# A change to a kernel

A Trainium2 kernel in Tile. Each change is traced through the code before it is run; then its result is given, and at the end why.

## The inputs

From the reference program:

~~~python
D_MODEL = 1024
BATCH = 1
SEQ = 256
DEPTH = 2
GRID_W = 64
CTX_LEN = 256
HEAD_DIM = 64
D_MIX = D_MODEL
D_RWKV = D_MIX // 2
D_CONV = D_MIX // 4
D_FOURIER = D_MIX - D_RWKV - D_CONV
N_RWKV_HEADS = D_RWKV // HEAD_DIM
N_CONV_GROUPS = D_CONV // HEAD_DIM
N_FOURIER_GROUPS = D_FOURIER // HEAD_DIM
D_DECAY_LORA = 64
D_AAA_LORA = 64
D_GATE_LORA = 128
D_FF = 2816
N_EXPERTS = 8
TOP_K = 2
D_FF_EXPERT = 3584
N_DENSE = (DEPTH + 1) // 2
N_MOE = DEPTH // 2
NORM_EPS = 1e-6
GN_EPS = 64e-5
POS_BASE = 10000.0
COL_SIZES = (D_RWKV, D_RWKV, D_DECAY_LORA, D_DECAY_LORA, D_AAA_LORA, D_AAA_LORA, D_RWKV, D_GATE_LORA,
             D_CONV, D_CONV, D_CONV, D_FOURIER)
D_STATE_COLS = 2 * D_RWKV + 2 * D_DECAY_LORA + 2 * D_AAA_LORA
D_IN = 4 * D_RWKV // 2 * 1 + D_RWKV + 2 * D_DECAY_LORA + 2 * D_AAA_LORA + D_GATE_LORA + 3 * D_CONV + D_FOURIER
kernel_name = "hybrid_rwkv7_shortconv_fourier_moe_dit"
_first_inputs = setup_inputs
_narrow_inputs = setup_inputs
~~~

The reference program's inputs, by name, type and shape:

~~~text
x: float32 [1, 256, 1024]
c: float32 [1, 1024]
ctx: float32 [1, 256, 1024]
c_ctx: float32 [1024]
ada_w: float32 [2, 1024, 6144]
ada_b: float32 [2, 6144]
norm_g: float32 [2, 4, 1024]
w_in: float32 [2, 1024, 2944]
w_out: float32 [2, 1024, 1024]
rwkv_mu: float32 [2, 2, 3, 512]
rwkv_mu_w: float32 [2, 2, 64]
rwkv_mu_a: float32 [2, 2, 64]
rwkv_w0: float32 [2, 2, 512]
rwkv_w2: float32 [2, 2, 64, 512]
rwkv_a0: float32 [2, 2, 512]
rwkv_a2: float32 [2, 2, 64, 512]
rwkv_g2: float32 [2, 128, 512]
rwkv_k_k: float32 [2, 512]
rwkv_k_a: float32 [2, 512]
rwkv_r_k: float32 [2, 8, 64]
rwkv_gn_w: float32 [2, 512]
rwkv_gn_b: float32 [2, 512]
conv_w: float32 [2, 3, 256]
ffn_w_gate: float32 [1, 1024, 2816]
ffn_w_up: float32 [1, 1024, 2816]
ffn_w_down: float32 [1, 2816, 1024]
router_w: float32 [1, 1024, 8]
router_b: float32 [1, 8]
moe_w_gate: float32 [1, 8, 1024, 3584]
moe_w_up: float32 [1, 8, 1024, 3584]
moe_w_down: float32 [1, 8, 3584, 1024]
~~~

## The kernel

This version passes the check below. Parts that the changes do not touch are left out, as marked.

~~~python
import math
from contextlib import ExitStack
import numpy as np
import concourse.bass as bass
import concourse.tile as tile
from concourse import mybir
F32 = mybir.dt.float32
F32R = mybir.dt.float32r
I32 = mybir.dt.int32
AF = mybir.ActivationFunctionType
OP = mybir.AluOpType
AX = mybir.AxisListType
PSUM = bass.MemoryType.PSUM
D = 1024
S = 256
NH = 8
HD = 64
DIN = 2944
DFF = 2816
NE = 8
DFE = 3584
EPS = 1e-6
GN_EPS = 64e-5
KAPPA = math.exp(-0.5)
# ... lines 25 to 55 left out
    def ax(n):
        an = (np.arange(n, dtype=f)[:, None] * omega[None]).astype(f).astype(np.float64)
        return np.concatenate([np.sin(an), np.cos(an)], -1).astype(f)
# ... lines 59 to 68 left out
class K:
    def __init__(self, nc, tc, A, out, dbg=None, stop=None):
        self.nc, self.tc, self.A, self.out = nc, tc, A, out
        self.dbg = dbg or {}
        self.stop = stop
        self.n = 0
        self.xs = None
    def mark(self, label):
        if not hasattr(self, "marks"):
            self.marks = []
        self.marks.append((self.nc.next_id(), label))
    def nm(self, s):
        self.n += 1
        return f"{s}_{self.n}"
    def pool(self, name, side="left", bufs=1):
        return self.tc.tile_pool(name=name, bufs=bufs, side=side, reuse_waits="tile")
    def ps(self, name="ps", tag="ch"):
        return self.psum.tile([128, 512], F32, name=self.nm(name), tag=tag, bufs={"ps": 1, "ch": 2, "sc": 2, "iv": 2, "fl": 1}[tag])
    def T(self, pool, shape, tag, dt=F32, bufs=None):
        return pool.tile(shape, dt, name=self.nm(tag), tag=tag, bufs=bufs)
    def split(self, hi, lo, src):
        self.nc.scalar.activation(hi, src, AF.Copy)
        self.nc.vector.tensor_tensor(lo, src, hi.bitcast(F32), op=OP.subtract)
    def mm3(self, ps, lh, ll, rh, rl, first, last):
        mm = self.nc.tensor.matmul
        mm(ps, lhsT=lh, rhs=rh, start=first, stop=False)
        mm(ps, lhsT=lh, rhs=rl, start=False, stop=False)
        mm(ps, lhsT=ll, rhs=rh, start=False, stop=last)
    def mm(self, ps, l, r, start=True, stop=True):
        i=self.nc.tensor.matmul(ps, lhsT=l, rhs=r, start=start, stop=stop)
        if not hasattr(self, "Ks"): self.Ks={}
        self.Ks[getattr(i,'name',None) or getattr(getattr(i,'ins',None),'name',None) or str(i)]=(l.shape[0],l.shape[-1],r.shape[-1])
    def tr(self, ps, src, n=128):
        self.nc.tensor.transpose(ps, src, self.ident[0:n, 0:n])
    def dump(self, name, ap):
        if name in self.dbg:
            self.nc.sync.dma_start(self.dbg[name], ap)
    def go(self):
        with ExitStack() as st:
            self.st = st
            self.const = st.enter_context(self.pool("const"))
            self.dram = st.enter_context(self.tc.tile_pool(name="dram", bufs=1, space=bass.MemoryType.DRAM))
            self.psp = ExitStack()
            self.psum = self.psp.enter_context(self.tc.tile_pool(name="psum", bufs=4, space=PSUM, reuse_waits="tile"))
            self.start()
            self.ard = self.dram.tile([2, 3, 128, 512], F32, name="ard")
# ... lines 115 to 118 left out
    def chk(self, name):
        return self.stop == name
    def start(self):
        nc, A = self.nc, self.A
        c = {}
        for name, shape in (("ident", [128, 128]), ("mask", [128, 128]), ("cent", [128, 128]), ("half", [128, 2]),
                            ("rows", [128, 256])):
            t = self.const.tile(shape, F32, name="k_" + name)
# ... lines 127 to 130 left out
        self.ada = self.const.tile([128, 8, 32], F32, name="ada")
# ... lines 132 to 142 left out
    def load_x(self, l, xs, tmp):
        nc, A = self.nc, self.A
        for t in range(2):
            nc.sync.dma_start(xs[0][:, t], A["ctx"][0, 128 * t:128 * t + 128])
            nc.sync.dma_start(xs[1][:, t], A["x"][0, 128 * t:128 * t + 128])
        pos = self.T(tmp, [128, 2, D], "pos")
        nc.scalar.dma_start(pos, A["c_pos"].rearrange("(t p) d -> p t d", p=128))
        nc.vector.tensor_tensor(xs[1], xs[1], pos, op=OP.add)
    def params(self, l):
        nc, A = self.nc, self.A
        pr = self.const.tile([68, 128], F32, name=f"pr{l}", tag="pr")
        d = nc.gpsimd.dma_start
        d(pr[0:24], A["rwkv_mu"][l].rearrange("d q (p n) -> (d q p) n", n=128))
        d(pr[24:32], A["rwkv_w0"][l].rearrange("d (p n) -> (d p) n", n=128))
        d(pr[32:40], A["rwkv_a0"][l].rearrange("d (p n) -> (d p) n", n=128))
        d(pr[40:44], A["rwkv_k_k"][l].rearrange("(p n) -> p n", n=128))
        d(pr[44:48], A["rwkv_k_a"][l].rearrange("(p n) -> p n", n=128))
        d(pr[48:52], A["rwkv_r_k"][l].rearrange("(p h) n -> p (h n)", h=2))
        d(pr[52:56], A["rwkv_gn_w"][l].rearrange("(p n) -> p n", n=128))
        d(pr[56:60], A["rwkv_gn_b"][l].rearrange("(p n) -> p n", n=128))
        d(pr[60:66], A["conv_w"][l].rearrange("t (p n) -> (t p) n", n=128))
        d(pr[66:67], A["rwkv_mu_w"][l].rearrange("d n -> (d n)").unsqueeze(0))
        d(pr[67:68], A["rwkv_mu_a"][l].rearrange("d n -> (d n)").unsqueeze(0))
        p = self.ps()
        self.tr(p[:, 0:68], pr, 68)
        P = self.const.tile([128, 68], F32, name=f"P{l}", tag="P")
        nc.vector.tensor_copy(P, p[:, 0:68])
        Q = self.const.tile([128, 68], F32, name=f"Q{l}", tag="Q")
        nc.vector.tensor_scalar(Q, P, -1.0, 1.0, op0=OP.mult, op1=OP.add)
        R = self.const.tile([128, 68], F32, name=f"R{l}", tag="R")
        nc.vector.tensor_scalar(R, P, 2.0, None, op0=OP.mult)
        H = self.const.tile([128, 68], F32, name=f"H{l}", tag="H")
        nc.vector.tensor_scalar(H, P, 0.5, None, op0=OP.mult)
        G = self.const.tile([128, 68], F32, name=f"G{l}", tag="G")
        nc.vector.tensor_scalar(G, P, -0.5, 1.0, op0=OP.mult, op1=OP.add)
        self.P, self.Q, self.R, self.H, self.G = P, Q, R, H, G
        lp = self.lp
        self.reset = lp.tile([128, 512], F32, name=f"reset{l}", tag="reset")
        d(self.reset, A["c_reset"])
        self.w2 = lp.tile([128, 512], F32, name=f"w2_{l}", tag="w2")
        d(self.w2, A["rwkv_w2"][l].rearrange("d r c -> (d r) c"))
        self.a2 = lp.tile([128, 512], F32, name=f"a2_{l}", tag="a2")
        d(self.a2, A["rwkv_a2"][l].rearrange("d r c -> (d r) c"))
        with self.pool(f"wts{l}", "right") as tmp:
            blk = self.T(tmp, [128, 128], "blk")
            d(blk, A["c_ones2"])
            head = self.T(tmp, [40, 512], "head")
            d(head[0:8], A["c_head"])
            d(head[32:40], A["c_head"])
            self.rones = lp.tile([128, 4, 128], F32, name=f"rones{l}", tag="rones")
            self.ksum = lp.tile([128, 4, 2], F32, name=f"ksum{l}", tag="ksum")
            for p in range(4):
                nc.vector.tensor_scalar(self.rones[:, p], blk, P[:, 48 + p:49 + p], None, op0=OP.mult)
                nc.vector.tensor_scalar(self.ksum[:, p], self.c["half"], P[:, 40 + p:41 + p], P[:, 40 + p:41 + p], op0=OP.mult, op1=OP.mult)
            hb = lp.tile([40, 512], F32, name=f"hb{l}", tag="hb")
            self.hb = []
            for r, name in ((0, "rwkv_k_k"), (32, "rwkv_gn_w")):
                t = hb[r:r + 8]
                d(t, A[name][l:l + 1].to_broadcast([8, 512]))
                nc.vector.tensor_tensor(t, t, head[r:r + 8], op=OP.mult)
                self.hb.append(t)
    def adaln(self, l, g, pool, nb, keep=False):
        self.mark(f'ada{l}{g}')
        nc, A = self.nc, self.A
        p = self.ps("ada", "fl")
        def rows(tag, fill, one):
            t = self.T(pool, [128, 512], tag, bufs=None if keep else nb)
            nc.gpsimd.memset(t, fill)
            for s in range(2):
                one(t, s)
            return t
        def bias():
            t = rows("br" if keep else "wa", 0.0, lambda t, s: nc.gpsimd.dma_start(t[s::32], A["ada_b"][l, 2048 * g:2048 * g + 2048].rearrange("(j n) -> j n", n=512)))
            if g != 1:
                h = slice(64, 128) if g == 0 else slice(0, 64)
                nc.gpsimd.tensor_scalar(t[h], t[h], 1.0, 0.0, op0=OP.add, op1=OP.add)
            return t
        def weight(t, s):
            for i, j in (((0, 2),), ((1, 0),), ((2, 0), (3, 2)))[g]:
                nc.gpsimd.dma_start(t[32 * j + s:32 * j + s + 33:32], A["norm_g"][l, i].rearrange("(j n) -> j n", n=512))
        if keep:
            br, ng = bias(), rows("ng", 1.0, weight)
        for k in range(8):
            for j in range(4):
                w = self.T(pool, [128, 512], "wa", bufs=nb)
                c0 = 2048 * g + 512 * j
                nc.sync.dma_start(w, A["ada_w"][l, 128 * k:128 * k + 128, c0:c0 + 512])
                self.mm(p[32 * j:32 * j + 32], self.ada[:, k, :], w, k == 0, k == 7)
                yield
        if not keep:
            br = bias()
        out = self.T(pool, [128, 512], "ao") if keep else br
        nc.vector.tensor_tensor(out, p, br, op=OP.add)
        if keep:
            nc.vector.tensor_tensor(out, out, ng, op=OP.mult)
            self.ar0 = out
        else:
            nc.gpsimd.tensor_tensor(out, out, rows("wa", 1.0, weight), op=OP.mult)
            nc.gpsimd.dma_start(self.ard[l, g], out)
    def mods(self, pool, l, g):
        t = self.T(pool, [128, 512], "mods", bufs=2)
        self.nc.sync.dma_start(t, self.ard[l, g])
        return t
    def mod_cols(self, name, ar, j0):
        nc = self.nc
        t = self.const.tile([128, 2, 4, 2], F32, name=self.nm(name), tag=name)
        p = self.ps()
        for m in range(4):
            self.tr(p[:, 128 * m:128 * m + 128], ar[:, 128 * m:128 * m + 128])
        v = p.rearrange("p (m j r) -> p j m r", m=4, r=32)
        nc.vector.tensor_copy(t, v[:, j0:j0 + 2, :, 0:2])
        return t.rearrange("p h m s -> p (h m) s")
    def row_bcast(self, pool, tag, ar, j0, s):
        nc = self.nc
        t = self.T(pool, [128, D], tag)
        for h in range(2):
            j = j0 + h
            p = self.ps()
            self.mm(p, self.c["rows"][32 * j:32 * j + 32, 128 * s:128 * s + 128], ar[32 * j:32 * j + 32])
            nc.scalar.activation(t[:, 512 * h:512 * h + 512], p, AF.Copy)
        return t
    def rstd(self, pool, ss, n, eps, tag):
        nc = self.nc
        t = self.T(pool, list(ss.shape), tag)
        nc.vector.tensor_scalar(t, ss, 1.0 / n, eps, op0=OP.mult, op1=OP.add)
        nc.scalar.activation(t, t, AF.Sqrt)
        nc.vector.reciprocal(t, t)
        return t
    def norm_x(self, pool, xs, tts, in_place=False):
        nc = self.nc
        ss = self.T(pool, [128, 4], "ss")
        for t in tts:
            junk = self.T(pool, [128, D], "junk")
            nc.scalar.activation(junk, xs[t // 2][:, t % 2], AF.Square, accum_out=ss[:, t:t + 1])
        r = self.rstd(pool, ss[:, tts[0]:tts[-1] + 1], D, EPS, "rs")
        xn = None if in_place else self.T(pool, [128, 4, D], "xn")
        for i, t in enumerate(tts):
            x = xs[t // 2][:, t % 2]
            nc.vector.tensor_scalar(x if in_place else xn[:, t], x, r[:, i:i + 1], None, op0=OP.mult)
        return xn
    def x_T(self, pool, xs, fill):
        self.norm_x(pool, xs, [0, 1, 2, 3], True)
        xT = self.T(pool, [128, 8, 512], "xT")
        for k in range(8):
            p = self.ps("xT")
            for t in range(4):
                self.tr(p[:, 128 * t:128 * t + 128], xs[t // 2][:, t % 2, 128 * k:128 * k + 128])
            if k % 2:
                self.nc.scalar.activation(xT[:, k], p, AF.Copy)
            else:
                self.nc.vector.tensor_copy(xT[:, k], p)
            next(fill)
            next(fill)
        return xT
    def norm_T(self, pool, xs, his, los, sc, sh, tts, xT=None):
        nc = self.nc
        if xT is None:
            xn = self.norm_x(pool, xs, tts)
        for k in range(8):
            if xT is None:
                p = self.ps("xT")
                for t in tts:
                    self.tr(p[:, 128 * t:128 * t + 128], xn[:, t, 128 * k:128 * k + 128])
            else:
                p = xT[:, k]
            h = self.T(pool, [128, 512], "h", bufs=2)
            for s in sorted({t // 2 for t in tts}):
                c = slice(256 * s, 256 * s + 256)
                hi, lo = his[s][:, k], los[s][:, k]
                nc.scalar.activation(hi, p[:, c], AF.Identity, scale=sc[:, k, s:s + 1], bias=sh[:, k, s:s + 1])
                nc.vector.tensor_scalar(h[:, c], p[:, c], sc[:, k, s:s + 1], sh[:, k, s:s + 1], op0=OP.mult, op1=OP.add)
                nc.vector.tensor_tensor(lo, h[:, c], hi.bitcast(F32), op=OP.subtract)
    def layer(self, l):
        nc, A = self.nc, self.A
        last = l == 1
        with ExitStack() as st:
            self.lp = st.enter_context(self.pool(f"lp{l}"))
            yp = st.enter_context(self.pool(f"y{l}"))
            self.acc = [self.T(yp, [128, 4, 256], f"acc{s}") if s or not last else None for s in range(2)]
            rs = ExitStack()
            self.fp = rs.enter_context(self.pool(f"fl{l}"))
            self.zd = self.dram.tile([23, 128, 2, 258], F32, name=f"zd{l}", tag="zd", bufs=2)
            self.yd = self.dram.tile([128, 2, 5, 256], F32, name=f"yd{l}", tag="yd", bufs=2)
            self.yr = self.dram.tile([128, 2, D], F32, name=f"yr{l}", tag="yr", bufs=2)
            hl = [self.T(self.fp, [128, 8, 256], n, F32R) for n in ("hi", "lo")]
            with self.pool(f"hc{l}", "right") as hp:
                hc = [self.T(hp, [128, 8, 256], n, F32R) for n in ("hi", "lo")]
                with self.pool(f"nrm{l}", "right") as tmp:
                    if l == 0:
                        xs = [self.T(tmp, [128, 2, D], f"x{s}") for s in range(2)]
                        self.load_x(l, xs, tmp)
                        mods = self.adaln(l, 0, tmp, 12, keep=True)
                        xT = self.x_T(tmp, xs, mods)
                        for _ in mods:
                            pass
                        ar = self.ar0
                    else:
                        xs, xT = self.xs, None
                        self.xd = self.dram.tile([128, 2, D], F32, name="xd")
                        nc.scalar.dma_start(self.xd, xs[1])
                        ar = self.mods(tmp, l, 0)
                    sh1 = self.mod_cols("sh1", ar, 0)
                    sc1 = self.mod_cols("sc1", ar, 2)
                    self.norm_T(tmp, xs, [hc[0], hl[0]], [hc[1], hl[1]], sc1, sh1, [0, 1, 2, 3], xT)
                self.pre = rs.enter_context(self.pool(f"pre{l}"))
                self.params(l)
                self.in_proj(l, 0, hp, *hc, range(10 if last else 23), 8, ("fl", "ch", "ch"), 3, 2)
            if last:
                self.xp.close()
            with self.pool(f"rw{l}", "right") as rw:
                self.rw = rw
                self.rwkv_all(l, last, lambda: self.in_proj(l, 1, self.fp, *hl, range(23), 4, ("fl",), 2, 2))
            rs.close()
            if self.chk(f"y{l}"):
                return True
            self.xp = ExitStack()
            xl = self.xp.enter_context(self.pool("xl", "right"))
            self.xs = [None if last else self.T(xl, [128, 2, D], "xc"), self.T(xl, [128, 2, D], "xl")]
            if last:
                nc.scalar.dma_start(self.xs[1], self.xd)
            with self.pool(f"out{l}", "right") as op:
                y = [None if last else self.T(op, [128, 2, D], "y0"), self.T(op, [128, 2, D], "y1")]
                if not last:
                    self.load_x(l, self.xs, op)
                    nc.scalar.dma_start(y[0], self.yr)
# ... lines 368 to 371 left out
        if self.chk(f"xa{l}"):
            return self.leave()
        if not last:
            self.ffn(l)
            self.dumpx(f"xb{l}")
            if self.chk(f"xb{l}"):
# ... lines 378 to 381 left out
    def leave(self):
        self.xp.close()
        return True
    def dumpx(self, name):
        if name in self.dbg:
            for s in range(2):
                self.nc.sync.dma_start(self.dbg[name][:, 2 * s:2 * s + 2], self.xs[s])
    def in_proj(self, l, s, pool, hi, lo, ms, nk, tags, nf, nw):
        self.mark(f'inp{s}')
        nc, A = self.nc, self.A
        for i, m in enumerate(ms):
            w = self.T(pool, [128, 8, 128], "wf", bufs=nf)
            nc.sync.dma_start(w, A["w_in"][l, :, 128 * m:128 * m + 128].rearrange("(k p) n -> p k n", p=128))
            p = self.ps("z", tags[i % len(tags)])
            for k0 in range(0, 8, nk):
                wh = self.T(pool, [128, nk, 128], "wh", F32R, nw)
                wl = self.T(pool, [128, nk, 128], "wl", F32R, nw)
                self.split(wh, wl, w[:, k0:k0 + nk])
                for k in range(nk):
                    self.mm3(p[:, 0:256], wh[:, k], wl[:, k], hi[:, k0 + k], lo[:, k0 + k], k0 + k == 0, k0 + k == 7)
            z = self.T(pool, [128, 258], "u", bufs=2)
            nc.gpsimd.memset(z[:, 0:258:257], 0.0)
            nc.scalar.activation(z[:, 1:257], p[:, 0:256], AF.Copy)
            nc.scalar.dma_start(self.zd[m, :, s], z)
    def mix(self, s, pool):
        self.mark(f'mix{s}')
        nc, A, zd, yd = self.nc, self.A, self.zd, self.yd
        V, GP, P = nc.vector, nc.gpsimd, self.P
        dft64 = self.T(pool, [128, 256], "wf", bufs=2)
        nc.sync.dma_start(dft64, A["c_dft64"])
        dft = self.T(pool, [128, 2, 2, 256], "wf", bufs=2)
        for i in range(2):
            nc.sync.dma_start(dft[:, i], A["c_dft256"][i].rearrange("(k p) n -> p k n", p=128))
        f = self.T(pool, [128, 2, 256], "u", bufs=2)
        nc.sync.dma_start(f, zd[21:23, :, s, 1:257].rearrange("m p n -> p m n"))
        gs = []
        for tt in range(2):
            p = self.ps("f1", "fl")
            for b in range(2):
                self.mm(p[:, 256 * b:256 * b + 256], f[:, b, 128 * tt:128 * tt + 128], dft64)
            g = self.T(pool, [128, 2, 2, 128], "wh", bufs=2)
            nc.scalar.activation(g.rearrange("p a b c -> p (a b c)"), p, AF.Copy)
            gs.append(g)
        p = self.ps("f2", "fl")
        for b in range(2):
            i = 0
            for tt in range(2):
                for q in range(2):
                    self.mm(p[:, 256 * b:256 * b + 256], gs[tt][:, b, q], dft[:, q, tt], i == 0, i == 3)
                    i += 1
        f = self.T(pool, [128, 2, 256], "u", bufs=2)
        nc.scalar.activation(f, p.rearrange("p (b n) -> p b n", b=2), AF.Copy)
        nc.scalar.dma_start(yd[:, s, 2:4], f)
        rows, n = (1, 256) if s == 0 else (4, 64)
        for b in range(2):
            h = self.T(pool, [128, 2, 256], "wl", bufs=2)
            for i in range(2):
                nc.sync.dma_start(h[:, i], zd[15 + 4 * i + b, :, s, 1:257])
            g = self.T(pool, [128, 2, 256], "u", bufs=2)
            nc.sync.dma_start(g[:, 0], zd[17 + b, :, s, 1:257])
            GP.tensor_tensor(h[:, 0], h[:, 0], h[:, 1], op=OP.mult)
            hv = h[:, 0].rearrange("p (r n) -> p r n", n=n)
            y = h[:, 1].rearrange("p (r n) -> p r n", n=n)
            w = lambda t: P[:, 60 + 2 * t + b:61 + 2 * t + b]
            V.tensor_scalar(y, hv, w(1), None, op0=OP.mult)
            V.scalar_tensor_tensor(y[:, :, 1:n], hv[:, :, 0:n - 1], w(0), y[:, :, 1:n], op0=OP.mult, op1=OP.add)
            V.scalar_tensor_tensor(y[:, :, 0:n - 1], hv[:, :, 1:n], w(2), y[:, :, 0:n - 1], op0=OP.mult, op1=OP.add)
            GP.tensor_tensor(g[:, 1], h[:, 1], g[:, 0], op=OP.mult)
            nc.gpsimd.dma_start(yd[:, s, b], g[:, 1])
        g = self.T(pool, [128, 256], "u", bufs=2)
        nc.sync.dma_start(g, zd[14, :, s, 1:257])
        nc.scalar.activation(g, g, AF.Tanh, scale=0.5)
        GP.tensor_scalar(g, g, 0.5, 0.5, op0=OP.mult, op1=OP.add)
        nc.gpsimd.dma_start(yd[:, s, 4], g)
    def rwkv_all(self, l, last, in_proj):
        self.Sst = None
        want = [not last, True]
        todo = [(s, g) for s in range(2) for g in range(2)]
        def prep(i):
            s, g = todo[i]
            self.keys(s, g)
            return [self.prelim(s, g, d, want[s]) for d in range(2)]
        def ada(*gs):
            for q in gs:
                for _ in self.adaln(*q, self.pre, 2):
                    pass
        pr = {0: prep(0)}
        sc = {0: self.scores(pr[0], want[0])}
        pr[1] = prep(1)
        for i in range(4):
            s, g = todo[i]
            if i < 3:
                sc[i + 1] = self.scores(pr[i + 1], want[todo[i + 1][0]])
            self.scan(want[s], s, g, pr[i], sc[i])
            if i == 0:
                in_proj()
            if i < 2:
                pr[i + 2] = prep(i + 2)
            if i == 0:
                ada(*([(1, 1)] if last else [(0, 1), (0, 2)]))
            if i == 1:
                if not last:
                    self.mix(0, self.fp)
                    self.out_proj(l, 0, self.fp, None, ("fl", "ps"), 2)
                self.mix(1, self.fp)
                ada((1, 2) if last else (1, 0))
    def tmp(self, a=4):
        return self.T(self.pre, [128, a, 512 // a], "t", bufs=6)
    def region(self, g, d):
        return slice(128 * g, 128 * g + 128) if d == 0 else slice(128 * (1 - g), 128 * (1 - g) + 128)
    def rd(self, ap, d):
        return ap if d == 0 else ap[..., ::-1]
    def window(self, s, g, d, m, n, tag, pt=slice(0, 128), bufs=2):
        t0 = self.region(g, d).start
        w = self.T(self.pre, [128, n, 130], tag, bufs=bufs)
        self.nc.sync.dma_start(w[pt], self.zd[m:m + n, pt, s, t0:t0 + 130].rearrange("m p n -> p m n"))
        return w
    def lerp(self, out, w, i, d, pt=slice(0, 128)):
        tmp = self.T(self.pre, [128, 128], "ltmp", bufs=2)
        self.nc.scalar.activation(tmp[pt], w[pt, 1:129], AF.Copy, scale=self.Q[pt, i:i + 1])
        self.nc.vector.scalar_tensor_tensor(self.rd(out, d), w[pt, 2 * d:2 * d + 128], self.P[pt, i:i + 1], tmp[pt],
                                            op0=OP.mult, op1=OP.add)
    def keys(self, s, g):
        self.mark(f'keys{s}{g}')
        nc, pre = self.nc, self.pre
        self.xk = {}
        pn = self.ps("kn", "ps")
        for d in range(2):
            w = self.window(s, g, d, 0, 4, "win")
            k = self.T(pre, [128, 4, 128], "xk", bufs=2)
            for p in range(4):
                self.lerp(k[:, p], w[:, p], 12 * d + p, d)
            self.xk[d] = k
            sq = self.tmp()
            nc.scalar.activation(sq, k, AF.Square)
            for p in range(4):
                c = 8 * d + 2 * p
                self.mm(pn[:, c:c + 2], sq[:, p], self.ksum[:, p])
        ss = self.T(pre, [128, 16], "kss")
        nc.vector.tensor_scalar(ss, pn[:, 0:16], 1e-24, None, op0=OP.max)
        ri = self.T(pre, [40, 2, 128], "kri", bufs=2)[0:8]
        self.rsqrt_rows(ss, ri, "ps")
        self.kri = [ri[:, d] for d in range(2)]
    def rsqrt_rows(self, ss, ri, tag):
        nc = self.nc
        nc.scalar.activation(ss, ss, AF.Sqrt)
        nc.vector.reciprocal(ss, ss)
        p = self.ps("rt", tag)
        n = ri.shape[1]
        for i in range(n):
            self.tr(p[0:8, 128 * i:128 * i + 128], ss[:, 8 * i:8 * i + 8])
        nc.scalar.activation(ri, p[0:8, 0:128 * n].rearrange("p (a b) -> p a b", b=128), AF.Copy)
    def head_bcast(self, ri, w, tag):
        p = self.ps("bc", tag)
        for q in range(4):
            self.mm(p[:, 128 * q:128 * q + 128], w[:, 128 * q:128 * q + 128], ri)
        return p.rearrange("p (a b) -> p a b", a=4)
    def prelim(self, s, g, d, want):
        self.mark(f'prel{s}{g}{d}')
        nc, pre = self.nc, self.pre
        P, H, G = self.P, self.H, self.G
        V, GP = nc.vector, nc.gpsimd
        col = lambda t, i: t[:, i:i + 1]
        half = slice(64 * d, 64 * d + 64)
        wwa = self.window(s, g, d, 8, 2, "winw", half)
        wv = self.window(s, g, d, 4, 4, "win")
        tw = self.T(pre, [128, 128], "tw")
        self.lerp(tw[half], wwa[:, 0], 66, d, half)
        nc.scalar.activation(tw[half], tw[half], AF.Tanh)
        ta = self.T(pre, [128, 128], "ta")
        self.lerp(ta[half], wwa[:, 1], 67, d, half)
        sg = self.tmp()
# ... lines 554 to 568 left out
        nc.scalar.activation(di, cum, AF.Exp, scale=KAPPA)
# ... lines 570 to 573 left out
        V.tensor_tensor(kn, k, self.head_bcast(self.kri[d], self.hb[0], "ps"), op=OP.mult)
# ... lines 575 to 606 left out
            else:
                tb = self.tmp()
                V.tensor_tensor(tb, pv, xv, op=OP.mult)
                GP.tensor_tensor(reg, tb, reg, op=OP.add)
        return dict(ar=ar, bk=bk, xv=xv, dc=dc)
    def scores(self, prep, want):
        self.mark('scores')
        nc, rw = self.nc, self.rw
        n = 128 if want else 64
        AT = self.T(rw, [128, 2, 2, 2, 4, 128], "AT", bufs=2)
        for c in range(2):
            for d in range(2):
                o = prep[d]
                for h in range(2):
                    p_ = self.ps("A", "iv")
                    hp = slice(64 * h, 64 * h + 64)
                    for p in range(4):
                        self.mm(p_[:, 128 * p:128 * p + n], o["bk"][hp, p, c].rearrange("p a b -> p (a b)"),
                                o["ar"][hp, p, c].rearrange("p a b -> p (a b)")[:, 0:n])
                    pv = p_.rearrange("p (a b) -> p a b", a=4)[:, :, 0:n]
                    mv = self.c["mask"].unsqueeze(1)[:, :, 0:n].to_broadcast([128, 4, n])
                    nc.vector.tensor_tensor(AT[:, c, d, h, :, 0:n], pv, mv, op=OP.mult)
        self.mark('inv')
        self.inverse(AT)
        self.mark('x')
        return AT
    def scan(self, want, s, g, prep, AT):
        self.mark(f'scan{s}{g}')
        nc, rw = self.nc, self.rw
        V = nc.vector
        Y = self.T(rw, [128, 2, 4, 128], "Y") if want else None
        for c in range(2):
            zero = s == 0 and g == 0 and c == 0
            BT, UV, R2 = [], [], []
            for d in range(2):
                uv = self.T(rw, [128, 4, 128], "UV", bufs=4)
                p_ = self.ps("V", "sc")
                for p in range(4):
                    self.mm(p_[64:128, 128 * p:128 * p + 128], prep[d]["xv"][:, p, 64 * c:64 * c + 64], self.c["cent"])
                nc.scalar.activation(uv[64:128].rearrange("p a b -> p (a b)"), p_[64:128], AF.Copy)
                bt = self.T(rw, [128, 4, 128], "BT", bufs=3)
                p_ = self.ps("BT", "sc")
                for p in range(4):
                    self.tr(p_[:, 128 * p:128 * p + 128], prep[d]["bk"][:, p, c].rearrange("p a b -> p (a b)"))
                nc.scalar.activation(bt.rearrange("p a b -> p (a b)"), p_, AF.Copy)
                r2 = self.T(rw, [64, 512], "Ra", bufs=4)
# ... lines 653 to 659 left out
            for d in range(2):
# ... lines 661 to 687 left out
                else:
                    V.tensor_tensor(Sn[:, d], pSv, Sd, op=OP.add)
                    V.tensor_tensor(Sn[:, d], Sn[:, d], dcb, op=OP.mult)
                if want:
                    for h in range(2):
                        py = self.ps("Y", "sc")
                        hp = slice(64 * h, 64 * h + 64)
                        for p in range(4):
                            o_ = py[hp, 64 * p:64 * p + 64]
                            if not zero:
                                self.mm(o_, Sd[hp, p], ar[hp, p, c, 1], True, False)
                            self.mm(o_, uv[:, p, hp], AT[:, c, d, h, p, 64:128], zero, True)
                        nc.scalar.activation(Y[hp, d, :, 64 * c:64 * c + 64],
                                             py[hp, 0:256].rearrange("p (a t) -> p a t", a=4), AF.Copy)
            self.Sst = Sn
        if want:
            self.readout(s, g, Y)
    def readout(self, s, g, Y):
        self.mark(f'read{s}{g}')
        nc, pre = self.nc, self.pre
        V = nc.vector
        pn = self.ps("yn", "sc")
        for d in range(2):
            sq = self.T(self.rw, [128, 4, 128], "rt", bufs=1)
            nc.scalar.activation(sq, Y[:, d], AF.Square)
            for p in range(4):
                c = 8 * d + 2 * p
                self.mm(pn[:, c:c + 2], sq[:, p], self.c["half"])
        ss = self.T(pre, [128, 16], "yss")
        V.tensor_scalar(ss, pn[:, 0:16], 1.0 / HD, GN_EPS, op0=OP.mult, op1=OP.add)
        ri = self.T(pre, [40, 2, 128], "kri", bufs=2)[32:40]
        self.rsqrt_rows(ss, ri, "sc")
        for d in range(2):
            t = self.T(self.rw, [128, 4, 128], "rt", bufs=1)
            V.tensor_tensor(t, Y[:, d], self.head_bcast(ri[:, d], self.hb[1], "sc"), op=OP.mult)
            reg = self.rd(self.acc[s][:, :, self.region(g, d)], d)
            nc.gpsimd.tensor_tensor(reg, t, reg, op=OP.add)
    def inverse(self, AT):
        nc, rw = self.nc, self.rw
        V = nc.vector
        NU = 32
        ATu = AT.rearrange("p c d h q n -> p (c d h q) n")
        A32 = self.T(rw, [64, 32, 32], "A32")
        for s in range(2):
            for hf in range(2):
                p = self.ps("iT", "iv")
                for t in range(16):
                    tt = 32 * s + 16 * hf + t
                    self.nc.tensor.transpose(p[0:NU, 32 * t:32 * t + 32], ATu[32 * s:32 * s + 32, :, tt],
                                             self.ident[32 * s:32 * s + 32, 32 * s:32 * s + 32])
                nc.scalar.activation(A32[32 * s:32 * s + 32, 16 * hf:16 * hf + 16], p[0:NU].rearrange("p (t j) -> p t j", j=32), AF.Copy)
        T32 = self.T(rw, [64, 32, 32], "T32")
        nc.gpsimd.memset(T32, 0.0)
        nc.gpsimd.memset(T32.rearrange("p a b -> p (a b)")[:, 0:1024:33], 1.0)
        tmp = self.T(rw, [64, 256], "itmp", bufs=1)
        for i in range(31):
            n, m = 31 - i, i + 1
            tv = tmp[:, 0:n * m].rearrange("p (a b) -> p a b", b=m)
            V.tensor_tensor(tv, A32[:, i + 1:32, i:i + 1].to_broadcast([64, n, m]),
                            T32[:, i:i + 1, 0:m].to_broadcast([64, n, m]), op=OP.mult)
            V.tensor_tensor(T32[:, i + 1:32, 0:m], T32[:, i + 1:32, 0:m], tv, op=OP.subtract)
        for b in range(4):
            p = self.ps("iB", "iv")
            for i in range(8):
                self.tr(p[0:32, 64 * i:64 * i + 64], T32[:, 8 * b + i], 64)
            pv = p[0:32].rearrange("p (i s u) -> p s u i", i=8, s=2)
            nc.scalar.activation(ATu[0:32, :, 8 * b:8 * b + 8], pv[:, 0], AF.Copy)
            V.tensor_copy(ATu[32:64, :, 32 + 8 * b:40 + 8 * b], pv[:, 1])
        T11 = self.T(rw, [32, NU, 32], "A32")
        for b in range(2):
            p = self.ps("iC", "iv")
            for i in range(16):
                self.tr(p[0:32, 32 * i:32 * i + 32], T32[0:32, :, 16 * b + i], 32)
            nc.scalar.activation(T11[:, :, 16 * b:16 * b + 16], p[0:32].rearrange("p (i u) -> p u i", i=16), AF.Copy)
        W = self.T(rw, [64, NU, 32], "T32")
        for b in range(2):
            p = self.ps("iW", "iv")
            for i in range(16):
                u = 16 * b + i
                self.mm(p[32:64, 32 * i:32 * i + 32], ATu[0:32, u, 32:64], T11[:, u])
            V.tensor_copy(W[32:64, 16 * b:16 * b + 16].rearrange("p a b -> p (a b)"), p[32:64])
        for b in range(2):
            p = self.ps("iG", "iv")
            for i in range(16):
                u = 16 * b + i
                self.mm(p[0:32, 32 * i:32 * i + 32], W[32:64, u], ATu[32:64, u, 32:64])
            V.tensor_scalar(ATu[0:32, 16 * b:16 * b + 16, 32:64], p[0:32].rearrange("p (u t) -> p u t", u=16), -1.0, None, op0=OP.mult)
    def add_normed(self, pool, y, l, g, j0, tts):
        self.mark('addn')
        nc = self.nc
        ss = self.T(pool, [128, 4], "oss", bufs=2)
        for i, t in enumerate(tts):
            junk = self.T(pool, [128, D], "ojunk")
            nc.scalar.activation(junk, y[:, i], AF.Square, accum_out=ss[:, i:i + 1])
        r = self.rstd(pool, ss[:, 0:len(tts)], D, EPS, "ors")
        ar = self.mods(pool, l, g)
        gb = {s: self.row_bcast(pool, f"gb{s}", ar, j0, s) for s in sorted({t // 2 for t in tts})}
        for i, t in enumerate(tts):
            x = self.xs[t // 2][:, t % 2]
            nc.vector.scalar_tensor_tensor(y[:, i], y[:, i], r[:, i:i + 1], gb[t // 2], op0=OP.mult, op1=OP.mult)
            nc.vector.tensor_tensor(x, x, y[:, i], op=OP.add)
    def out_proj(self, l, s, pool, y, tags, nf):
        self.mark(f'outp{s}')
        nc, A = self.nc, self.A
        hi = self.T(pool, [128, 8, 256], "hi", F32R)
        lo = self.T(pool, [128, 8, 256], "lo", F32R)
        for k2 in range(2):
            f = self.T(pool, [128, 2, 256], "u", bufs=2)
            nc.sync.dma_start(f, self.yd[:, s, 2 * k2:2 * k2 + 2])
            ks = slice(4 + 2 * k2, 6 + 2 * k2)
            self.split(hi[:, ks], lo[:, ks], f)
        g2 = self.T(pool, [128, 512], "wh", bufs=2)
        nc.sync.dma_start(g2, A["rwkv_g2"][l])
        sg = self.T(pool, [128, 256], "u", bufs=2)
        nc.sync.dma_start(sg, self.yd[:, s, 4])
        acc = self.acc[s]
        for p2 in range(2):
            p = self.ps("gate", tags[p2])
            for i in range(2):
                q = 2 * p2 + i
                pv = p[:, 256 * i:256 * i + 256]
                self.mm(pv, g2[:, 128 * q:128 * q + 128], sg)
                nc.vector.scalar_tensor_tensor(acc[:, q], acc[:, q], self.R[:, 56 + q:57 + q], pv, op0=OP.add, op1=OP.mult)
            ks = slice(2 * p2, 2 * p2 + 2)
            self.split(hi[:, ks], lo[:, ks], acc[:, ks])
        for n in range(2):
            ns = slice(512 * n, 512 * n + 512)
            ps = [self.ps("o", tags[t]) for t in range(2)]
            for k2 in range(4):
                w = self.T(pool, [128, 2, 512], "wf", bufs=nf)
                nc.sync.dma_start(w, A["w_out"][l, (512 + 256 * k2) % D:(512 + 256 * k2) % D + 256, ns].rearrange("(k p) n -> p k n", p=128))
                for i in range(2):
                    k = (4 + 2 * k2 + i) % 8
                    wh = self.T(pool, [128, 512], "wh", F32R, 2)
                    wl = self.T(pool, [128, 512], "wl", F32R, 2)
                    self.split(wh, wl, w[:, i])
                    for t in range(2):
                        self.mm3(ps[t], hi[:, k, 128 * t:128 * t + 128], lo[:, k, 128 * t:128 * t + 128], wh, wl, k == 4, k == 3)
            for t in range(2):
                if y is not None:
                    nc.scalar.activation(y[:, t, ns], ps[t], AF.Copy)
                else:
                    u = self.T(pool, [128, 512], "u", bufs=2)
                    nc.scalar.activation(u, ps[t], AF.Copy)
                    nc.scalar.dma_start(self.yr[:, t, ns], u)
    def ffn(self, l):
        self.mark('ffn')
        nc, A = self.nc, self.A
        tts = [0, 1, 2, 3]
        with self.pool(f"ffn{l}") as fp:
            sh2 = self.mod_cols("sh2", self.mods(fp, l, 1), 2)
            sc2 = self.mod_cols("sc2", self.mods(fp, l, 2), 0)
            hi = self.T(fp, [128, 8, 512], "hi", F32R)
            lo = self.T(fp, [128, 8, 512], "lo", F32R)
            with self.pool(f"fnrm{l}") as tmp:
                self.norm_T(tmp, self.xs, [hi[:, :, 256 * s:256 * s + 256] for s in range(2)], [lo[:, :, 256 * s:256 * s + 256] for s in range(2)], sc2, sh2, tts)
            with self.pool(f"ffb{l}") as fb:
                y = self.T(fb, [128, 4, D], "yr")
# ... lines 846 to 896 left out
    def ranks(self, pool, src, n, lt):
        V = self.nc.vector
# ... lines 899 to 911 left out
    def moe(self, l):
        nc, A = self.nc, self.A
        V, T = nc.vector, self.T
        x = self.xs[1]
        with self.pool("moe") as mp:
# ... lines 917 to 991 left out
            with self.tc.tile_pool(name="psm", bufs=1, space=PSUM, reuse_waits="tile") as pp, self.pool("exp") as ep:
                Experts(self, mp, ep, pp, h2, pq, gq, ei, mc[:, 72:328]).go()
            self.psum = pp
class Experts:
    def __init__(self, k, mp, ep, pp, h2, pq, gq, ei, iota):
        self.k, self.mp, self.ep, self.pp = k, mp, ep, pp
        self.nc, self.A = k.nc, k.A
        self.h2, self.pq, self.gq, self.ei, self.iota = h2, pq, gq, ei, iota
    def T(self, shape, tag, dt=F32, bufs=1):
        return self.k.T(self.ep, shape, tag, dt, bufs)
    def ps(self, tag):
        return self.pp.tile([128, 512], F32, name=self.k.nm(tag), tag=tag, bufs={"tr": 2, "gu": 2, "dn": 4}[tag])
    def go(self):
        nc, k = self.nc, self.k
        self.y = k.T(self.mp, [128, 2, D], "ymoe")
        nc.gpsimd.memset(self.y, 0.0)
        tiles = [[(0, 0, 128), (0, 128, 64)]] + [[(q, 0, 128)] for q in range(1, 7)] + [[(7, 0, 64)]]
        self.run(tiles, [[tiles[0][0], tiles[0][1], tiles[7][0]]] + [[tiles[q][0], tiles[q + 1][0]] for q in (1, 3, 5)])
        for q, s0, n in ((0, 192, 64), (1, 128, 128), (2, 128, 64)):
            cnt = nc.values_load(self.ei[0:1, 8 + q:9 + q], min_val=0, max_val=S)
            with k.tc.If(cnt > s0):
                self.run([[(q, s0, n)]], [[(q, s0, n)]])
        self.end()
# ... lines 1015 to 1044 left out
    def gather(self, tiles):
        nc, k, V = self.nc, self.k, self.nc.vector
        n = sum(t[2] for t in tiles)
        P = self.T([128, 2, 256], "P", F32R, 2)
# ... lines 1049 to 1060 left out
                p = self.ps("tr")
# ... lines 1062 to 1076 left out
        for tl in tiles:
# ... lines 1078 to 1088 left out
            p = self.ps("tr")
# ... lines 1090 to 1097 left out
            self.st[tl] = dict(lh=lh, PT=pt, g=g)
    def weights(self, ev, name, rows, cols, shape):
        w = self.T(shape, "wf", bufs=5)
        self.nc.sync.dma_start(w, self.A[name][0][bass.ds(ev, 1), rows, cols][0].rearrange("(k p) n -> p k n", p=128))
# ... lines 1102 to 1108 left out
        return r
    def prod(self, p, lh, wh, wl, first, last):
        mm = self.nc.tensor.matmul
        mm(p, lhsT=lh[0], rhs=wh, start=first, stop=False)
        if len(lh) == 2:
            mm(p, lhsT=lh[0], rhs=wl, start=False, stop=False)
            mm(p, lhsT=lh[1], rhs=wh, start=False, stop=last)
        else:
            mm(p, lhsT=lh[0], rhs=wl, start=False, stop=last)
    def gate_up(self, ev, tiles, c, up, a):
        nc, V = self.nc, self.nc.vector
        ps = {}
# ... lines 1121 to 1145 left out
            p = self.ps("tr")
# ... lines 1147 to 1183 left out
                    p = self.ps("tr")
# ... lines 1185 to 1206 left out
_INS = ["x", "c", "ctx", "c_ctx", "ada_w", "ada_b", "norm_g", "w_in", "w_out", "rwkv_mu", "rwkv_mu_w", "rwkv_mu_a",
# ... lines 1208 to 1210 left out
def kernel(**inputs):
# ... lines 1212 to 1217 left out
    A = {n[3:]: nc.dram_tensor(n, a.shape, mybir.dt.from_np(a.dtype), kind="ExternalInput").ap() for n, a in arrays.items()}
    out = nc.dram_tensor("out", (1, S, D), F32, kind="ExternalOutput").ap()
# ... lines 1220 to 1223 left out
~~~

## The check

Each version is built for the chip and then run in the instruction-level simulator with its race detector on. The run must end, and the outputs must be finite and agree with the reference within bounds. A version can fail by a data race, a semaphore race, a deadlock, NaN or inf, wrong values, a read of memory that it has not written, or a refusal by the build. The simulator fills memory that was never written with NaN and refuses most reads of bytes that still belong to an earlier tile. Tile gives a tile its slot at its first write; tiles of one tag take their slots in the order in which the code first writes them, while other ready work may be reordered; a deadlock over slots is found when the kernel is built.

## Change 1, to the kernel above

~~~diff
--- before.py
+++ after.py
@@ -201,18 +201,18 @@
                 d(t, A[name][l:l + 1].to_broadcast([8, 512]))
                 nc.vector.tensor_tensor(t, t, head[r:r + 8], op=OP.mult)
                 self.hb.append(t)
-    def adaln(self, l, g, pool, nb, keep=False):
+    def adaln(self, l, g, pool, nb=None, keep=False):
         self.mark(f'ada{l}{g}')
         nc, A = self.nc, self.A
         p = self.ps("ada", "fl")
         def rows(tag, fill, one):
-            t = self.T(pool, [128, 512], tag, bufs=None if keep else nb)
+            t = self.T(pool, [128, 512], tag, bufs=None if keep else 2)
             nc.gpsimd.memset(t, fill)
             for s in range(2):
                 one(t, s)
             return t
         def bias():
-            t = rows("br" if keep else "wa", 0.0, lambda t, s: nc.gpsimd.dma_start(t[s::32], A["ada_b"][l, 2048 * g:2048 * g + 2048].rearrange("(j n) -> j n", n=512)))
+            t = rows("br" if keep else "u", 0.0, lambda t, s: nc.gpsimd.dma_start(t[s::32], A["ada_b"][l, 2048 * g:2048 * g + 2048].rearrange("(j n) -> j n", n=512)))
             if g != 1:
                 h = slice(64, 128) if g == 0 else slice(0, 64)
                 nc.gpsimd.tensor_scalar(t[h], t[h], 1.0, 0.0, op0=OP.add, op1=OP.add)
@@ -223,12 +223,11 @@
         if keep:
             br, ng = bias(), rows("ng", 1.0, weight)
         for k in range(8):
+            w = self.T(pool, [128, 2048], "wa" if keep else ("hi", "lo")[k % 2], bufs=nb if keep else None)
+            nc.sync.dma_start(w, A["ada_w"][l, 128 * k:128 * k + 128, 2048 * g:2048 * g + 2048])
             for j in range(4):
-                w = self.T(pool, [128, 512], "wa", bufs=nb)
-                c0 = 2048 * g + 512 * j
-                nc.sync.dma_start(w, A["ada_w"][l, 128 * k:128 * k + 128, c0:c0 + 512])
-                self.mm(p[32 * j:32 * j + 32], self.ada[:, k, :], w, k == 0, k == 7)
-                yield
+                self.mm(p[32 * j:32 * j + 32], self.ada[:, k, :], w[:, 512 * j:512 * j + 512], k == 0, k == 7)
+            yield
         if not keep:
             br = bias()
         out = self.T(pool, [128, 512], "ao") if keep else br
@@ -237,7 +236,7 @@
             nc.vector.tensor_tensor(out, out, ng, op=OP.mult)
             self.ar0 = out
         else:
-            nc.gpsimd.tensor_tensor(out, out, rows("wa", 1.0, weight), op=OP.mult)
+            nc.gpsimd.tensor_tensor(out, out, rows("u", 1.0, weight), op=OP.mult)
             nc.gpsimd.dma_start(self.ard[l, g], out)
     def mods(self, pool, l, g):
         t = self.T(pool, [128, 512], "mods", bufs=2)
@@ -292,26 +291,28 @@
             else:
                 self.nc.vector.tensor_copy(xT[:, k], p)
             next(fill)
-            next(fill)
         return xT
     def norm_T(self, pool, xs, his, los, sc, sh, tts, xT=None):
         nc = self.nc
         if xT is None:
             xn = self.norm_x(pool, xs, tts)
-        for k in range(8):
-            if xT is None:
-                p = self.ps("xT")
-                for t in tts:
-                    self.tr(p[:, 128 * t:128 * t + 128], xn[:, t, 128 * k:128 * k + 128])
-            else:
-                p = xT[:, k]
-            h = self.T(pool, [128, 512], "h", bufs=2)
-            for s in sorted({t // 2 for t in tts}):
-                c = slice(256 * s, 256 * s + 256)
-                hi, lo = his[s][:, k], los[s][:, k]
-                nc.scalar.activation(hi, p[:, c], AF.Identity, scale=sc[:, k, s:s + 1], bias=sh[:, k, s:s + 1])
-                nc.vector.tensor_scalar(h[:, c], p[:, c], sc[:, k, s:s + 1], sh[:, k, s:s + 1], op0=OP.mult, op1=OP.add)
-                nc.vector.tensor_tensor(lo, h[:, c], hi.bitcast(F32), op=OP.subtract)
+        def one(s, k, p):
+            hi, lo = his[s][:, k], los[s][:, k]
+            h = self.T(pool, [128, 256], "h", bufs=4)
+            nc.scalar.activation(hi, p, AF.Identity, scale=sc[:, k, s:s + 1], bias=sh[:, k, s:s + 1])
+            nc.vector.tensor_scalar(h, p, sc[:, k, s:s + 1], sh[:, k, s:s + 1], op0=OP.mult, op1=OP.add)
+            nc.vector.tensor_tensor(lo, h, hi.bitcast(F32), op=OP.subtract)
+        for s in sorted({t // 2 for t in tts}):
+            for k in range(8):
+                if xT is not None:
+                    one(s, k, xT[:, k, 256 * s:256 * s + 256])
+                elif k % 2 == 0:
+                    p = self.ps("xT")
+                    for i in range(2):
+                        for t in range(2):
+                            self.tr(p[:, 256 * i + 128 * t:256 * i + 128 * t + 128], xn[:, 2 * s + t, 128 * (k + i):128 * (k + i) + 128])
+                    for i in range(2):
+                        one(s, k + i, p[:, 256 * i:256 * i + 256])
     def layer(self, l):
         nc, A = self.nc, self.A
         last = l == 1
@@ -331,7 +332,7 @@
                     if l == 0:
                         xs = [self.T(tmp, [128, 2, D], f"x{s}") for s in range(2)]
                         self.load_x(l, xs, tmp)
-                        mods = self.adaln(l, 0, tmp, 12, keep=True)
+                        mods = self.adaln(l, 0, tmp, 5, keep=True)
                         xT = self.x_T(tmp, xs, mods)
                         for _ in mods:
                             pass
@@ -346,7 +347,12 @@
                     self.norm_T(tmp, xs, [hc[0], hl[0]], [hc[1], hl[1]], sc1, sh1, [0, 1, 2, 3], xT)
                 self.pre = rs.enter_context(self.pool(f"pre{l}"))
                 self.params(l)
-                self.in_proj(l, 0, hp, *hc, range(10 if last else 23), 8, ("fl", "ch", "ch"), 3, 2)
+                self.rwkv_start(l)
+                late = 6 if last else 14
+                order = [0, 1, 2, 3, 8, 9, 4, 5, 6, 7] + list(range(10, 14))
+                self.in_proj(l, 0, hp, *hc, order[:late], 8, ("fl", "ch", "ch"), 3, 2)
+                self.prep(0)
+                self.in_proj(l, 0, hp, *hc, order[late:10] if last else range(14, 23), 8, ("fl", "ch", "ch"), 3, 2)
             if last:
                 self.xp.close()
             with self.pool(f"rw{l}", "right") as rw:
@@ -453,21 +459,23 @@
         nc.scalar.activation(g, g, AF.Tanh, scale=0.5)
         GP.tensor_scalar(g, g, 0.5, 0.5, op0=OP.mult, op1=OP.add)
         nc.gpsimd.dma_start(yd[:, s, 4], g)
+    def rwkv_start(self, l):
+        self.want = [l == 0, True]
+        self.todo = [(s, g) for s in range(2) for g in range(2)]
+        self.pr = {}
+    def prep(self, i):
+        s, g = self.todo[i]
+        self.keys(s, g)
+        self.pr[i] = [self.prelim(s, g, d, self.want[s]) for d in range(2)]
     def rwkv_all(self, l, last, in_proj):
         self.Sst = None
-        want = [not last, True]
-        todo = [(s, g) for s in range(2) for g in range(2)]
-        def prep(i):
-            s, g = todo[i]
-            self.keys(s, g)
-            return [self.prelim(s, g, d, want[s]) for d in range(2)]
+        want, todo, pr, prep = self.want, self.todo, self.pr, self.prep
         def ada(*gs):
             for q in gs:
-                for _ in self.adaln(*q, self.pre, 2):
+                for _ in self.adaln(*q, self.fp):
                     pass
-        pr = {0: prep(0)}
         sc = {0: self.scores(pr[0], want[0])}
-        pr[1] = prep(1)
+        prep(1)
         for i in range(4):
             s, g = todo[i]
             if i < 3:
@@ -476,7 +484,7 @@
             if i == 0:
                 in_proj()
             if i < 2:
-                pr[i + 2] = prep(i + 2)
+                prep(i + 2)
             if i == 0:
                 ada(*([(1, 1)] if last else [(0, 1), (0, 2)]))
             if i == 1:
~~~

### Trace

**Step 1: the hunks in order.**
- `adaln` signature and `rows`: `nb` becomes optional. The non-keep rows move from tag `wa` in `self.pre` to tag `u`, bufs 2.
- `adaln` loop: one `[128, 2048]` load per k (8 KiB per partition) replaces four `[128, 512]` loads. Tag is `wa` for keep, else `hi`/`lo`. There is one `yield` per k.
- `adaln` tail: the norm rows take `u`.
- `x_T`: one `next(fill)` per k.
- `norm_T`: stream-by-stream order, `h` becomes `[128, 256]` with bufs 4, and one PSUM tile holds two k of one stream.
- `layer`: `nb` goes from 12 to 5. `in_proj` for s = 0 is split around a new early `self.prep(0)`, with `late = 6 if last else 14`.
- `rwkv_start`, `prep`, `rwkv_all`: closures become attributes, and `ada` uses `self.fp`.

**Step 2: does the generator run dry in `x_T`?** There are eight k trips and so eight yields. `x_T` calls `next(fill)` eight times. The eighth call stops at the yield of k = 7. `for _ in mods: pass` then resumes past the loop and sets `self.ar0`. No StopIteration escapes.

**Step 3: `adaln` matmuls.** At k = 0, `w[:, 512 * j:512 * j + 512]` is `[128, 512]`. The output is `p[32 * j:32 * j + 32]`, with j = 0..3 giving the four quadrants of one bank. The column offset 2048·g + 512·j matches the old `c0`. Each start clears only its own quadrant, as the Trainium skill's PSUM page says the zero region is the bank times the written quadrants. The middle k accumulates and k = 7 stops. The values agree with the old code.

**Step 4: can `hi`/`lo` in `self.fp` be taken too early?** The first `hi`/`lo` there are the `hl` tiles, `[128, 8, 256]`, 8 KiB, one slot each. Their last reader is `in_proj(l, 1, self.fp, *hl, ...)`, called at i == 0 before `ada(...)`. The `adaln` loads for k = 0 and 1 therefore come after the last `hl` reads, and k = 2 waits for the four matmuls of k = 0. At i == 1 in layer 0, `out_proj` takes the same tags before the later `ada`, again in code order. No tile written later is needed to free an earlier one, so no cycle arises here.

**Step 5: tag `u` in `self.fp`.** `br` takes one slot, and `rows("u", 1.0, weight)` takes the other while `br` is still live as `out`. Two slots suffice, because nothing else of that tag is first written before `nc.gpsimd.dma_start(self.ard[l, g], out)`. The size is 2 KiB, equal to the `[128, 512]` `u` of `out_proj`. The memsets and the final GpSimd multiply have SBUF operands only; the PSUM read is the VectorE add. All are legal.

**Step 6: space at the layer-0 norm.** `wa` grows from 12·2 = 24 KiB to 5·8 = 40 KiB. `nrm0` on the right holds about x 16, pos 8, br 2, ng 2, wa 40, ao 2, junk 4, xT 16 and h 4, which is 94 KiB. `hc` has 16 + wf 12 + wh 8 + wl 8 + u 2, about 46. The left side has lp 10, y 8, fl 36 (16 + 8 + 4 + 4 + 4) and visible constants near 6, which is 60. The sum is about 200 KiB against the roughly 208 usable that the Trainium skill's SBUF page gives. Some of `start` is left out, so further constants there are unknown; the printed lines do not exceed the limit. `pre` loses its `wa` slots.

**Step 7: `norm_T` rewrite.** For s = 0, k = 0 the four transposes fill columns 0..511 of `p`: i = 0 at 0 and 128, i = 1 at 256 and 384. `one(s, k + i, p[:, 256 * i:256 * i + 256])` consumes each half. The last trip, s = 1, k = 6, covers k = 6 and 7 with `xn[:, 2]` and `xn[:, 3]`. With `xT`, the slice `256 * s` selects the same tokens as before. `h` uses four slots and each is read right after its write. Every `hi`/`lo` block is covered.

**Step 8: early `prep(0)`, layer 0.** `order[:14]` is 0,1,2,3,8,9,4,5,6,7,10..13, so blocks 0..13 of `zd` for s = 0 are stored first. `keys(0, 0)` reads `self.window(s, g, d, 0, 4, "win")`. `prelim` reads blocks 8–9 and 4–7; part of its body is left out, and 10–13 are the receptance blocks by `COL_SIZES`. `self.rw` is not yet set at this point, but the printed `prelim` lines allocate from `pre`. Gate, conv and Fourier blocks 14..22 follow and are read only by `mix`. Layer 0 has its printed inputs.

**Step 9: early `prep(0)`, layer 1.** `late` is 6, and `order[:6]` is [0, 1, 2, 3, 8, 9]. Each such trip ends in `nc.scalar.dma_start(self.zd[m, :, s], z)`, so blocks 0–3, 8 and 9 exist for s = 0. Then `self.prep(0)` runs, with `todo[0] = (0, 0)`. `keys` reads 0..3, which is satisfied. `prelim(0, 0, 0, False)` executes `wv = self.window(s, g, d, 4, 4, "win")`, which is `self.zd[4:8, pt, 0, 0:130]`. Who has written blocks 4..7? Only the next call, `in_proj(l, 0, hp, *hc, order[late:10] ...)` with [4, 5, 6, 7], stores them, and it stands after `prep(0)` in the code.

**Step 10: could the tracker or old data rescue that read?** Dependencies follow code order: a later store becomes a write that waits for the earlier read, not a producer for it. `zd1` is a different tile from `zd0`, whose blocks 4..7 were written. Even shared bytes would be the earlier tile's. The read of `wv` is unconditional and does not depend on `want`, and the values feed `xv`, hence the scan state. The load happens on every schedule.

**Step 11: the forecast.** Steps 2 to 8 leave no fault in the printed lines, with the space total of step 6 the only soft spot at build. Step 9 is certain: in layer 1, the value window for s = 0 is loaded from `zd` blocks 4–7 before any store to them. The race detector should see nothing, since the later stores are ordered behind the reads. The likely first report is the read of never-written DRAM; NaN carried onward is the other face of the same fault.

Verdict before the run: it reads memory that it has not written, or goes out of bounds (chance of passing: 3 in 100).

### Result

The version produced NaN or inf.

~~~text
NonfiniteError: zd1_9012 has 66560 nan elements, 100%
~~~

## Trying a fix

Step 9 found it: the 66560 NaN elements of zd1 are 4·128·130, exactly the `wv` window over blocks 4–7, and 100% means none was stored. `late` must cover all ten blocks in layer 1; moving this bound keeps the early `prep(0)`.

~~~diff
--- before.py
+++ after.py
@@ -349,5 +349,5 @@
                 self.params(l)
                 self.rwkv_start(l)
-                late = 6 if last else 14
+                late = 10 if last else 14
                 order = [0, 1, 2, 3, 8, 9, 4, 5, 6, 7] + list(range(10, 14))
                 self.in_proj(l, 0, hp, *hc, order[:late], 8, ("fl", "ch", "ch"), 3, 2)
~~~

All of blocks 0–9 are now stored before `prep(0)` in layer 1, and `order[10:10]` makes the second `in_proj` loop empty. The old `range(10)` shows that these blocks suffice there. No tile or slot is added. The remaining risk is a second fault later in layer 1 that the NaN hid, in the loads through `hi`, `lo` and `u` or in a left-out line; it looks small. Chance of passing: 90 in 100.

The patched version passed the check.

The run confirms the cure on the simulator; the patched version was not run on a chip. All ten blocks are stored before `prep(0)` in layer 1, with no other order added. Given up is the split in layer 1: no `in_proj` trip for s = 0 stands after `prep(0)` there, since the second call's list is now empty. Layer 0's bound of 14 needed no mending. The pass covers the other hunks only together; none was tested alone.

## Why change 1 failed

The deciding rule comes from the code order and the check: a load gets only what earlier code stored, and the simulator fills unwritten memory with NaN. A store that follows the load in the code waits for it and cannot feed it.

In the original kernel, `in_proj` over `range(10 if last else 23)` ended before `rwkv_all` called `prep`.

A chip would be harmed too (not run): the load would take whatever the DRAM held. That this reaches the scan through `xv` is inferred, since the lines of `prelim` that fill `xv` are left out.

The trace in hindsight. The cause was reached: step 9 decided it, with the right line and layer. Step 11 and the verdict put the class of the report first as a read of never-written memory. The report was a NonfiniteError on that same read, which step 11 had named as "the other face of the same fault".

The result settles step 6's doubt about space, because the build went through. It also agrees with step 10, since 100% NaN shows no old data under the window. Steps 6 and 8 leaned on left-out parts of `start` and `prelim`; the finding did not. The patched version's pass bears the cause out.

To carry over. When a producer loop is split and a consumer is moved between its halves, list for each layer the block numbers that the code before the consumer stores and compare them with every block range the consumer loads.
